# A change to a kernel

A Trainium2 kernel in raw Bass. Each change is traced through the code before it is run; then its result is given, and at the end why.

## The inputs

From the reference program:

~~~python
D_MODEL = 1024
BATCH = 1
SEQ = 1024
DEPTH = 1
DEC_BATCH = 8
DEC_SEQ = 4
PAST_LEN = 2048
PAGE_SIZE = 128
HEAD_DIM = 64
MIX_WIDTH = D_MODEL
DIFF_HEADS = MIX_WIDTH // (4 * HEAD_DIM)
DIFF_WIDTH = DIFF_HEADS * 2 * HEAD_DIM
DIL_WIDTH = MIX_WIDTH - DIFF_WIDTH
DIL_HEADS = DIL_WIDTH // HEAD_DIM
DIL_CONFIGS = ((128, 1), (512, 4), (2048, 16))
MAX_WINDOW = max(w for w, _ in DIL_CONFIGS)
PROJ_WIDTH = 3 * DIFF_WIDTH + 3 * DIL_WIDTH
ROPE_THETA = 10000.0
ATTN_SCALE = HEAD_DIM ** -0.5
Q_BLOCK = 128
N_KEYS = 128
N_EXPERTS = N_KEYS * N_KEYS
PEER_HEADS = 8
PEER_QDIM = 256
PEER_TOPK = 16
PEER_BLOCK = 128
NORM_EPS = 1e-6
SUBLN_EPS = 1e-5
NEG_INF = -1e30
kernel_name = "hymba_diffattn_dilated_peer_adaln_step"
_drawn_inputs = setup_inputs
def setup_inputs(seed: int = 0) -> dict:
    key = jax.random.key(seed)
    ks = jax.random.split(key, 24)
    f32 = jnp.float32
    n_pages = PAST_LEN // PAGE_SIZE
    n_used = DEC_BATCH * n_pages
    n_pool = n_used + max(1, n_used // 4)
    win_buf = min(MAX_WINDOW, PAST_LEN)
    def nrm(k, shape, s=1.0):
        return jax.random.normal(k, shape, f32) * s
    page_table = jax.random.permutation(ks[6], n_pool)[:n_used].reshape(DEC_BATCH, n_pages).astype(jnp.int32)
    return {
        "x_prompt": nrm(ks[0], (BATCH, SEQ, D_MODEL)),
        "x_sample": nrm(ks[1], (DEC_BATCH, DEC_SEQ, D_MODEL)),
        "cache_k_diff": nrm(ks[2], (DEPTH, n_pool, PAGE_SIZE, DIFF_HEADS, 2 * HEAD_DIM)),
        "cache_v_diff": nrm(ks[3], (DEPTH, n_pool, PAGE_SIZE, DIFF_HEADS, 2 * HEAD_DIM)),
        "state_k_win": nrm(ks[4], (DEPTH, DEC_BATCH, win_buf, DIL_HEADS, HEAD_DIM)),
        "state_v_win": nrm(ks[5], (DEPTH, DEC_BATCH, win_buf, DIL_HEADS, HEAD_DIM)),
        "page_table": page_table,
        "c_prompt": nrm(ks[7], (BATCH, D_MODEL)),
        "c_sample": nrm(ks[8], (DEC_BATCH, D_MODEL)),
        "ada_w": nrm(ks[9], (DEPTH, D_MODEL, 6 * D_MODEL), D_MODEL ** -0.5),
        "ada_b": nrm(ks[10], (DEPTH, 6 * D_MODEL), 0.01),
        "norm_attn_g": 1.0 + nrm(ks[11], (DEPTH, D_MODEL), 0.01),
        "norm_ffn_g": 1.0 + nrm(ks[12], (DEPTH, D_MODEL), 0.01),
        "w_in": nrm(ks[13], (DEPTH, D_MODEL, PROJ_WIDTH), D_MODEL ** -0.5),
        "w_o": nrm(ks[14], (DEPTH, MIX_WIDTH, D_MODEL), MIX_WIDTH ** -0.5),
        "diff_lambda": nrm(ks[15], (DEPTH, 4, HEAD_DIM), 0.1),
        "diff_subln_g": 1.0 + nrm(ks[16], (DEPTH, 2 * HEAD_DIM), 0.01),
        "peer_wq": nrm(ks[17], (DEPTH, D_MODEL, PEER_HEADS * PEER_QDIM), D_MODEL ** -0.5),
        "peer_keys": nrm(ks[18], (DEPTH, PEER_HEADS, 2, N_KEYS, PEER_QDIM // 2), (PEER_QDIM // 2) ** -0.5),
        "peer_u": nrm(ks[19], (DEPTH, N_EXPERTS, D_MODEL), D_MODEL ** -0.5),
        "peer_v": nrm(ks[20], (DEPTH, N_EXPERTS, D_MODEL), PEER_HEADS ** -0.5),
        "final_norm_g": 1.0 + nrm(ks[21], (D_MODEL,), 0.01),
    }
def setup_inputs(seed=0):
    import zlib
    import numpy as np
    out = dict(_drawn_inputs(seed))
    spreads = {}
    factors = {'ada_b': 3.217,
     'norm_attn_g': 6.442,
     'norm_ffn_g': 23.991,
     'diff_subln_g': 38.915,
     'final_norm_g': 29.862}
    for name, (base, spread) in spreads.items():
        noise = np.random.default_rng([zlib.crc32(name.encode()), seed]).standard_normal(out[name].shape)
        drawn = base * np.exp(spread * noise) if base else spread * noise
        out[name] = __import__('jax').numpy.asarray(drawn.astype(out[name].dtype))
    for name, factor in factors.items():
        out[name] = (out[name] * factor).astype(out[name].dtype)
    return out
~~~

## The kernel

This version passes the check below. Parts that the changes do not touch are left out, as marked.

~~~python
import math
from contextlib import ExitStack
import concourse.bass as bass
import numpy as np
from concourse import mybir
ACT = mybir.ActivationFunctionType
ALU = mybir.AluOpType
AX = mybir.AxisListType
F32 = mybir.dt.float32
F32R = mybir.dt.float32r
U32 = mybir.dt.uint32
I32 = mybir.dt.int32
ds = bass.ds
P = 128
D = 1024
KC = D // P
TP = 1024
NT = TP // P
NSEQ, SQ = 8, 4
TS = NSEQ * SQ
T = TP + TS
# ... lines 22 to 38 left out
ND = 5
DT = ND * P
NBD, WD = 2, DT // 2
GTK = T - DT
GP = NT - ND
STEPS = GP * P + TS
# ... lines 45 to 93 left out
def project(nc, io, keep):
# ... lines 95 to 101 left out
    BLOCKS = NMOD // PHASES
# ... lines 103 to 106 left out
    with ExitStack() as ctx:
# ... lines 108 to 176 left out
        def own_of(n):
            return slice(CUT * n, CUT * (n + 1))
# ... lines 179 to 182 left out
        def part(n):
            return slice(0, P) if tile(n) < NT else slice(P - TS, P)
# ... lines 185 to 190 left out
        with nc.Block() as block:
# ... lines 192 to 331 left out
            def _(pe):
# ... lines 333 to 350 left out
                def unit(n):
# ... lines 352 to 361 left out
                    cols = slice(i * P, (i + 1) * P) if i < NT else slice(T - P, T)
                    for k in range(KC):
# ... lines 364 to 367 left out
                        mm = split_product(nc, pj[:, n % BANKS], hi[:, k, cols], lo[:, k, cols], whi[:, gi % 2, k],
# ... lines 369 to 397 left out
            def _(v):
# ... lines 399 to 411 left out
                def scaled(n, k):
                    own = own_of(n)
                    if KC * n + k >= 2:
                        v.wait_ge(lo_done, KC * n + k - 1)
                    nc.vector.scalar_tensor_tensor(out=work[:, k % 2, own], in0=xT[:, k, own], scalar=keep.gs1[:, k, 0:1],
                                                   in1=rstd[:, own], op0=ALU.mult, op1=ALU.mult).then_inc(h_done, 1)
# ... lines 418 to 483 left out
                for n in range(2):
                    scaled(n, 0)
                    for k in range(KC):
                        if k + 1 < KC:
                            scaled(n, k + 1)
# ... lines 489 to 499 left out
            def _(pool):
                def low_w(m):
# ... lines 502 to 504 left out
                    ks_of = slice(half * HALF, (half + 1) * HALF)
# ... lines 506 to 519 left out
def load_pages(sp, io, keep, b):
    for p in range(PAGES):
        page = sp.value_load(keep.pages[0:1, b * PAGES + p:b * PAGES + p + 1], min_val=0,
                             max_val=io["kv_pages"].shape[0] - 1)
        sp.dma_start(keep.kv0[:, p], io["kv_pages"][ds(page, 1)].rearrange("a p n -> (a p) n")).then_inc(keep.kv0_in, 16)
def prompt_attn(nc, io, keep):
# ... lines 526 to 530 left out
    with ExitStack() as ctx:
# ... lines 532 to 559 left out
        win_out = [nc.alloc_semaphore(f"a_win_out{u}") for u in range(2)]
# ... lines 561 to 576 left out
        with nc.Block() as block:
            @block.sync
            def _(sp):
                sp.dma_start(bias[:], io["t_prompt_bias"]).then_inc(bias_in, 16)
                sp.dma_start(keep.pages[:], io["page_table"].rearrange("b g -> (b g)").unsqueeze(0)).then_inc(pages_in, 16)
                for j in range(CHUNKS):
                    g, c, u = j // CH, j % CH, j % 2
                    cols = slice(c * P, (c + 1) * P)
                    if j >= 2:
                        sp.wait_ge(turned, fill_qk[j - 2, 3] + 1)
                    for t in range(2):
                        sp.dma_start(qk[:, u, t], view[:, :, 3 * g + t, cols]).then_inc(qk_in[u], 16)
                    if j >= 2:
                        sp.wait_ge(mixed, NB * (j - 1))
                    sp.dma_start(vv[:, u], view[:, :, 3 * g + 2, cols]).then_inc(v_in[u], 16)
# ... lines 592 to 594 left out
            def _(pe):
# ... lines 596 to 606 left out
                def scores(t):
# ... lines 608 to 613 left out
                    for c0 in range(0, w, 512):
                        c1 = min(w, c0 + 512)
                        for s in range(2):
                            rows = slice(HD * s, HD * s + HD)
# ... lines 618 to 630 left out
                def mix(t):
# ... lines 632 to 637 left out
                    for k in range(i + 1):
# ... lines 639 to 641 left out
                        else:
                            for s in range(2):
                                rows = slice(HD * s, HD * s + HD)
# ... lines 645 to 736 left out
            def _(pool):
                with pool.Fori(0, WIN_SHARES // 2) as i:
                    for u in range(2):
                        copy_window(pool, io, "v", 2 * i + u).then_inc(win_out[u], 16)
                        pool.wait_ge(win_out[u], 16 * i + 16)
# ... lines 742 to 746 left out
def sample_attn(nc, io, keep):
# ... lines 748 to 753 left out
    with ExitStack() as ctx:
# ... lines 755 to 788 left out
        kv_in = [keep.kv0_in, nc.alloc_semaphore("s_kv1_in")]
# ... lines 790 to 810 left out
        with nc.Block() as block:
# ... lines 812 to 897 left out
            def _(v):
# ... lines 899 to 910 left out
                def unit(b, g):
                    u = 2 * b + g
                    col = slice(u, u + 1)
# ... lines 914 to 947 left out
                for c in range(CH):
# ... lines 949 to 953 left out
                    for s in range(2):
                        rows = slice(HD * s, HD * s + HD)
# ... lines 956 to 959 left out
            def _(act):
                for u in range(UNITS):
                    col = slice(u, u + 1)
# ... lines 963 to 973 left out
def mix_out(nc, io, keep):
    BLOCKS = (slice(DT, T), slice(0, WD), slice(WD, DT))
# ... lines 976 to 978 left out
    OWN = GP * P
    UNITS = NBL * KC
    HEADS = list(range(CH, KC)) + list(range(CH))
    with ExitStack() as ctx:
# ... lines 983 to 992 left out
        hr = sb("o_hr", [P, GP + 1, D])
# ... lines 994 to 1042 left out
        with nc.Block() as block:
            @block.sync
            def _(sp):
# ... lines 1046 to 1062 left out
                for b in range(NBL):
# ... lines 1064 to 1067 left out
                    if b == 1:
                        sp.wait_ge(h_rows, KC)
                        sp.dma_start(io["s_h"][0:GP].rearrange("g p d -> p g d"), hr[:, 0:GP]).then_inc(stored, 16)
                        for n in range(P // TS):
                            sp.dma_start(io["s_h"][GP, n * TS:(n + 1) * TS], hr[0:TS, GP]).then_inc(stored, 16)
                sp.wait_ge(stored, 16 * (2 * NBL + 1 + P // TS))
            @block.scalar
            def _(act):
# ... lines 1076 to 1101 left out
                def rows_away(k):
                    act.wait_ge(h_turned, k + 1)
                    cols = slice(k * P, (k + 1) * P)
                    pt = pB[:, bank_of(k)].rearrange("p (g n) -> p g n", n=P)
                    nc.scalar.activation(hr[:, 0:GP, cols], pt[:, 0:GP], ACT.Copy)
                    nc.scalar.activation(hr[0:TS, GP, cols], pt[0:TS, GP], ACT.Copy).then_inc(h_rows, 1)
# ... lines 1108 to 1161 left out
            def _(pe):
# ... lines 1163 to 1183 left out
                def turn(k):
# ... lines 1185 to 1190 left out
                    for g in range(GP):
                        nc.tensor.transpose(pt[:, g], hg[:, k % 2, g * P:(g + 1) * P], keep.ident[:])
                    nc.tensor.transpose(pt[0:TS, GP], late[:, k], keep.ident[:]).then_inc(h_turned, 1)
# ... lines 1194 to 1202 left out
                for c in range(CH):
                    for b in range(NBL):
# ... lines 1205 to 1207 left out
                        rows = slice(TS * c, TS * c + TS)
# ... lines 1209 to 1221 left out
            def _(v):
                def add(m):
# ... lines 1224 to 1232 left out
                    cols = slice(BLOCKS[b].start, BLOCKS[b].start + own(b))
                    nc.vector.scalar_tensor_tensor(out=row[:, cols], in0=pj[:, m % BANKS, 0:own(b)], scalar=gate[:, 0:1],
                                                   in1=row[:, cols], op0=ALU.mult, op1=ALU.add).then_inc(added, 1)
                def scaled(b, k):
                    m = KC * b + k
                    if m >= 2:
                        v.wait_ge(lo_done, m - 1)
                    if b == 0 and k >= 2:
                        v.wait_ge(hg_done, k - 1)
                    cols = slice(BLOCKS[b].start, BLOCKS[b].start + own(b))
                    nc.vector.scalar_tensor_tensor(out=part[:, m % 2, 0:own(b)], in0=keep.OT[:, place(k), cols],
                                                   scalar=keep.gs2[:, k, 0:1], in1=rstd[:, 0:own(b)], op0=ALU.mult,
                                                   op1=ALU.mult).then_inc(scaled_done, 1)
                def low(b, k):
                    m = KC * b + k
                    w = own(b)
                    v.wait_ge(scaled_done, m + 1)
                    v.wait_ge(hi_done, m + 1)
                    nc.vector.scalar_tensor_tensor(out=lo_of(b, k)[:, 0:w], in0=part[:, m % 2, 0:w],
                                                   scalar=keep.mod[:, SHIFT2 * KC + k, 0:1], in1=hi_of(b, k)[:, 0:w],
                                                   op0=ALU.add, op1=ALU.subtract).then_inc(lo_done, 1)
                def late_columns():
                    def seqs(ap):
                        return ap.rearrange("p k (b q) -> p k b q", b=NSEQ)
                    def each(vec):
                        return vec.unsqueeze(3).to_broadcast([P, vec.shape[1], NSEQ, SQ])
                    for n in (0, CH):
                        x = nc.vector.tensor_tensor(seqs(late[:, n:n + CH]), seqs(keep.OT[:, place(n):place(n) + CH, TP:T]),
                                                    each(keep.gs2[:, n:n + CH, 1:NCOND]), ALU.mult)
                    step(v, dve, x)
                    step(v, dve, nc.vector.tensor_tensor(late[:], late[:], rstd[:, OWN:GTK].unsqueeze(1)
                                                         .to_broadcast([P, KC, TS]), ALU.mult))
                    nc.vector.tensor_tensor(seqs(late[:]), seqs(late[:]),
                                            each(keep.mod[:, SHIFT2 * KC:(SHIFT2 + 1) * KC, 1:NCOND]), ALU.add
                                            ).then_inc(late_done, 1)
                    v.wait_ge(late_done, 1)
                step(v, dve, nc.vector.tensor_scalar(sub[:], keep.param[:, GSUB:GSUB + 1], (1.0 - LAM_INIT) / TS, None, ALU.mult))
                v.wait_ge(head_summed, CH)
                for b in range(NBL):
                    nc.vector.tensor_scalar(hrs[:, BLOCKS[b]], pB[:, b, 0:width(b)], 1.0 / P, SUBLN_EPS, ALU.mult, ALU.add
                                            ).then_inc(head_mean, 1)
                v.wait_ge(head_root, 1)
                nc.vector.reciprocal(hrs, hrs).then_inc(head_rstd, 1)
                for c in range(CH):
                    for b in range(NBL):
                        q = NBL * c + b
                        v.wait_ge(spread, q + 1)
                        head = keep.OT[:, c, BLOCKS[b]]
                        nc.vector.scalar_tensor_tensor(out=head, in0=head, scalar=sub[:], in1=pB[:, q % BANKS, 0:width(b)],
                                                       op0=ALU.mult, op1=ALU.mult).then_inc(normed, 1)
                for m in range(KC):
                    add(m)
                for b in range(NBL):
                    v.wait_ge(summed, KC * (b + 1))
                    nc.vector.tensor_scalar(rstd[:, 0:width(b)], pB[:, b, 0:width(b)], 1.0 / D, EPS, ALU.mult, ALU.add
                                            ).then_inc(mean_done, 1)
                    v.wait_ge(rooted, b + 1)
# ... lines 1290 to 1299 stand in the diff
                        nc.vector.tensor_tensor(keep.lo_g[:, :, OWN:GTK], late[:], keep.hi_g[:, :, OWN:GTK], ALU.subtract
                                                ).then_inc(late_lo, 1)
def split_product(nc, out, lhs_hi, lhs_lo, rhs_hi, rhs_lo, start, stop):
    nc.tensor.matmul(out, lhs_hi, rhs_hi, start=start, stop=False)
    nc.tensor.matmul(out, lhs_hi, rhs_lo, start=False, stop=False)
    return nc.tensor.matmul(out, lhs_lo, rhs_hi, start=False, stop=stop)
def peer_route(nc, io, keep):
    HALF = P // 2
    GT = 4
    SLOTS = 4
    BEST = 8
    NEAR, FEW = 4, 4
    CAND = NEAR * TOPK + (TOPK - NEAR) * FEW
    NGT = P // GT
    GROUPS = NGT // 2
    ORDER = list(range(ND, NT)) + list(range(ND)) + [NT]
    PLACE = {i: n for n, i in enumerate(ORDER)}
    WIDE = (GTK, DT)
    PER_TILE = WIN_SHARES // (ND - 1)
    COPY_EVERY = -(-NGT // PER_TILE)
    assert PER_TILE * (ND - 1) == WIN_SHARES and -(-NGT // COPY_EVERY) == PER_TILE
    with ExitStack() as ctx:
        def sb(name, shape, dt=F32):
            return ctx.enter_context(nc.sbuf_tensor(name, shape, dt))
        room = keep.OT[:].rearrange("p k t -> p (k t)")
        s, rest = (room[:, n * NHC * NK:(n + 1) * NHC * NK].rearrange("p (c n) -> p c n", n=NK) for n in range(2))
        hot1, hot2 = (room[:, n * NHC * NK:(n + 1) * NHC * NK].rearrange("p (s t n) -> p s t n", s=SLOTS, t=GT)
                      for n in range(2, 4))
        top = room[:, 4 * NHC * NK:4 * NHC * NK + NHC * TOPK].rearrange("p (c k) -> p c k", c=NHC)
        at = sb("r_at", [P, NHC, TOPK], U32)
        atf = at[:].bitcast(F32)
        sums = sb("r_sums", [P, PH, TOPK * TOPK])
        best = sb("r_best", [P, PH, TOPK])
        place = sb("r_place", [P, PH, TOPK], U32)
        part = sb("r_part", [P, 4, PH * TOPK], U32)
        partf = sb("r_partf", [P, 4, PH * TOPK])
        far = sb("r_far", [P, PH * TOPK])
        pick = sb("r_pick", [P, 3, PH * TOPK])
        den = sb("r_den", [P, PH])
        rden = sb("r_rden", [P, PH])
        pickT = sb("r_pickT", [P, 4, P])
        off = sb("r_off", [P, 2, 2, NK])
        second = sb("r_second", [P, SLOTS, GT])
        wh = sb("q_wh", [P, 2, KC, P], F32R)
        wl = sb("q_wl", [P, 2, KC, P], F32R)
        G = sb("r_G", [P, 2, NK, HALF])
        spare = G[:].rearrange("p h i t -> p (h i t)")
        wq = spare[:, 0:2 * D].rearrange("p (u k n) -> p u k n", u=2, k=KC)
        keysT = spare[:, 2 * D:2 * D + NHC * NK].rearrange("p (c n) -> p c n", c=NHC)
        at0 = 2 * D + NHC * NK
        qT = spare[:, at0:at0 + 2 * DT].rearrange("p (u t) -> p u t", u=2)
# ... lines 1351 to 1377 left out
        g_stored = keep.g_stored
        sample_done = nc.alloc_semaphore("r_sample_done")
# ... lines 1380 to 1387 left out
        with nc.Block() as block:
            @block.sync
            def _(sp):
# ... lines 1391 to 1400 left out
                for x in range(2 * NHC):
# ... lines 1402 to 1406 left out
                    if x < NHC:
                        sp.dma_start(io["s_s"][DT:TP, c].rearrange("(i p) n -> p i n", p=P), S[:, x % 2, 0:GP]
                                     ).then_inc(s_stored[x % 2], 16)
                        sp.dma_start(io["s_s"][TP:T, c], S[0:TS, x % 2, GP]).then_inc(s_stored[x % 2], 16)
# ... lines 1411 to 1421 left out
                def store(i):
                    for h in range(2):
                        sp.wait_ge(g_out, NGT * i + GROUPS * (h + 1))
                        sp.dma_start(gview[:, :, i * P + HALF * h:i * P + HALF * (h + 1)], G[:, h]).then_inc(g_stored[h], 16)
                for n in range(GP, len(ORDER)):
                    load(n)
                    if n >= GP + 2:
                        store(n - GP - 2)
                store(ND - 1)
            @block.vector
            def _(v):
                def rows(i, g):
# ... lines 1434 to 1436 left out
                    for t in range(GT - 1):
                        col = slice(GT * g + t, GT * g + t + 1)
# ... lines 1439 to 1441 left out
                def search(i, between):
# ... lines 1443 to 1464 left out
                    for a, b, lo, hi in ((slice(0, NEAR), TOPK, 0, NEAR * TOPK), (slice(NEAR, TOPK), FEW, NEAR * TOPK, CAND)):
# ... lines 1466 to 1525 left out
                def gather_list(i):
                    w, t = width(i), i - ND
                    wgt, scale = total(i)
                    idx = keep.g_idx[:, t * P:(t + 1) * P] if w == P else keep.s_idx[:]
# ... lines 1530 to 1533 left out
                    else:
                        x.then_inc(sample_done, 1)
# ... lines 1536 to 1539 left out
                    else:
                        x.then_inc(sample_done, 1)
# ... lines 1542 to 1568 left out
            def _(act):
                def scores_away(x):
# ... lines 1571 to 1577 left out
                    else:
                        nc.scalar.activation(S[:, u, 0:GP], pS[:, u, 0:GP], ACT.Copy)
                        nc.scalar.activation(S[0:TS, u, GP], pS[0:TS, u, GP], ACT.Copy).then_inc(s_out, 1)
# ... lines 1581 to 1583 left out
                        act.wait_ge(scored, x - 1)
                    if x >= NHC:
                        nc.scalar.activation(qT[:, x % 2].rearrange("p (b w) -> p b w", b=NBD), pq[:, x % 2, :, 0:WD],
                                             ACT.Copy).then_inc(q_out, 1)
                    else:
                        nc.scalar.activation(qT[:, x % 2, 0:GTK], pq[:, x % 2, 0, 0:GTK], ACT.Copy).then_inc(q_out, 1)
                def exps(i):
                    w, n = width(i), PLACE[i]
                    act.wait_ge(shifted, n + 1)
                    nc.scalar.activation(pick[0:w, 2], pick[0:w, 2], ACT.Exp).then_inc(exp_done, 1)
                for x in range(2 * NHC):
                    queries_away(x)
                    if x:
                        scores_away(x - 1)
                    if x in (NHC + 6, NHC + 11):
                        exps(ND if x == NHC + 6 else ND + 1)
                scores_away(2 * NHC - 1)
                exps(ND + 2)
                def make(i, g):
                    u = g % SLOTS
                    col = slice(GT * g + GT - 1, GT * g + GT)
                    for n in range(2):
                        x = nc.scalar.activation(off[:, n, g % 2], keep.iota[:], ACT.Abs, scale=-1.0, bias=pickT[:, n, col])
                    x.then_inc(off_done, 1)
                    act.wait_ge(off_done, NGT * i + g + 1)
                    if NGT * i + g >= SLOTS:
                        act.wait_ge(spread, NGT * i + g - SLOTS + 1)
                    nc.scalar.activation(hot1[:, u, GT - 1], off[:, 0, g % 2], ACT.Relu, scale=pickT[:, 3, col],
                                         bias=pickT[:, 2, col])
                    nc.scalar.activation(hot2[:, u, GT - 1], off[:, 1, g % 2], ACT.Relu, scale=-1.0,
                                         bias=keep.ones[:, 0:1]).then_inc(last_done, 1)
                def leave(i, g):
                    h, at = g // GROUPS, GT * (g % GROUPS)
                    act.wait_ge(spread, NGT * i + g + 1)
                    if i:
                        act.wait_ge(g_stored[h], 16 * i)
                    nc.scalar.activation(G[:, h, :, at:at + GT], pG[:, g % SLOTS].rearrange("p t i -> p i t"),
                                         ACT.Copy).then_inc(g_out, 1)
                for i in range(ND):
                    exps(i)
                    act.wait_ge(pick_out, i + 1)
                    for g in range(SLOTS):
                        make(i, g)
                    for g in range(NGT):
                        leave(i, g)
                        if g + SLOTS < NGT:
                            make(i, g + SLOTS)
                        if i < ND - 1 and g % COPY_EVERY == 0:
                            copy_window(act, io, "k", PER_TILE * i + g // COPY_EVERY).then_inc(keep.win_out, 16)
                        if i == ND - 1 and g == NGT - SLOTS:
                            exps(NT)
# ... lines 1635 to 1641 stand in the diff
                for x in range(2 * NHC):
                    u = x % 2
                    pool.wait_ge(wq_in[u], 16 * (x // 2) + 16)
                    if x >= 2:
                        pool.wait_ge(queried, x - 1)
                    nc.gpsimd.tensor_copy(wh[:, u], wq[:, u]).then_inc(hi_done, 1)
                    pool.wait_ge(hi_done, x + 1)
                    nc.gpsimd.tensor_tensor(wl[:, u], wq[:, u], wh[:, u], ALU.subtract).then_inc(lo_done, 1)
                for i in range(ND):
                    pool.wait_ge(pick_out, i + 1)
                    for q in range(NGT // SLOTS):
                        g0 = SLOTS * q
                        done = NGT * i + g0
                        if done:
                            pool.wait_ge(hot2_done, done)
                        nc.gpsimd.tensor_copy(second[:].rearrange("p s t -> p (s t)"),
                                              pickT[:, 1, GT * g0:GT * (g0 + SLOTS)]).then_inc(second_done, 1)
                        pool.wait_ge(second_done, NGT // SLOTS * i + q + 1)
                        for u in range(SLOTS):
                            if done + u >= SLOTS:
                                pool.wait_ge(spread, done + u - SLOTS + 1)
                            for t in range(GT - 1):
# ... lines 1664 to 1669 stand in the diff
                    u = x % 2
                    pe.wait_ge(lo_done, x + 1)
                    if x >= 2:
                        pe.wait_ge(q_out, x - 1)
                    if x < NHC:
                        for k in range(KC):
                            mm = split_product(nc, pq[:, u, 0, 0:GTK], wh[:, u, k], wl[:, u, k], keep.hi_g[:, k],
                                               keep.lo_g[:, k], k == 0, k == KC - 1)
                    else:
                        for b in range(NBD):
                            cols = slice(b * WD, (b + 1) * WD)
                            for k in range(KC):
                                mm = split_product(nc, pq[:, u, b, 0:WD], wh[:, u, k], wl[:, u, k], keep.hi_d[:, k, cols],
                                                   keep.lo_d[:, k, cols], k == 0, k == KC - 1)
                    mm.then_inc(queried, 1)
                def scores(x):
                    u, c = x % 2, x % NHC
                    pe.wait_ge(q_out, x + 1)
                    if x >= NHC:
                        pe.wait_ge(s_out, x)
                    elif x >= 2:
                        pe.wait_ge(s_out, x - 1)
                    for i in range(ND if x >= NHC else GP + 1):
                        w = P if x >= NHC or i < GP else TS
                        mm = nc.tensor.matmul(pS[0:w, u if i < 4 else 2, i % 4], qT[:, u, i * P:i * P + w], keysT[:, c],
                                              start=True, stop=True)
                    mm.then_inc(scored, 1)
                pe.wait_ge(keys_in, 16)
                for x in range(2 * NHC):
                    queries(x)
                    if x:
                        scores(x - 1)
                scores(2 * NHC - 1)
                for i in range(ND):
                    pe.wait_ge(picked, i + 1)
                    for n in range(3):
                        x = nc.tensor.transpose(pp[:, n * P:(n + 1) * P], pick[:, n], keep.ident[:])
                    x.then_inc(pick_turned, 1)
                    for g in range(NGT):
                        u, done = g % SLOTS, NGT * i + g
                        pe.wait_ge(hot1_done, done + 1)
                        pe.wait_ge(hot2_done, done + 1)
                        pe.wait_ge(last_done, done + 1)
                        if done >= SLOTS:
                            pe.wait_ge(g_out, done - SLOTS + 1)
                        else:
                            pe.wait_ge(q_out, 2 * NHC)
                        for t in range(GT):
                            x = nc.tensor.matmul(pG[:, u, t], hot2[:, u, t], hot1[:, u, t], start=True, stop=True)
                        x.then_inc(spread, 1)
CQ = 4
NQ = NK // CQ
# ... lines 1722 to 1725 left out
def peer_experts(nc, io, keep):
    with ExitStack() as ctx:
# ... lines 1728 to 1777 left out
        NR = 2 * STEPS // NQ
        assert NR * NQ == 2 * STEPS
# ... lines 1780 to 1784 left out
        def dots_of(j):
            return None if j and j % 2 == 0 else (j + 1) // 2 if j + 1 < 2 * STEPS else None
        def sums_of(j):
            return (j // 2 - 1 if j and j % 2 == 0 else STEPS - 1 if j == 2 * STEPS - 1 else None)
        def row(view, c):
            return view[ds(c, 1)].rearrange("a e d -> (a e) d")
        def tile_of(s):
            return min(s // P, GP)
        def first_of(s):
            return s % P == 0 and s // P <= GP
        def last_of(s):
            return s == STEPS - 1 or (s % P == P - 1 and s // P < GP)
        with nc.Block() as block:
            @block.sync
            def _(sp):
                for u in range(2):
                    sp.dma_start(vv[:, u], vview[u]).then_inc(v_in[u], 16)
                for n in range(2):
                    sp.wait_ge(keep.g_stored[n], 16 * ND)
# ... lines 1804 to 1815 left out
            def _(pe):
                pe.sem_inc(p_done, 2)
                pe.sem_inc(added, SUMS)
                def dot(i, c):
                    pe.wait_ge(ul_done, CQ * i + c + 1)
                    for b in range(NBD):
                        m = NBD * c + b
                        pe.wait_ge(p_done, DOTS * i + m + 1)
                        cols = slice(b * WD, (b + 1) * WD)
                        for k in range(KC):
                            x = split_product(nc, pa[:, m % 2, 0:WD], uh[:, c % 2, k], ul[:, c % 2, k],
                                              keep.hi_d[:, k, cols], keep.lo_d[:, k, cols], k == 0, k == KC - 1)
                        x.then_inc(dotted, 1)
                def out(i):
                    pe.wait_ge(vl_done, CQ * i + CQ)
                    for b in range(NBD):
                        cols = slice(b * WD, (b + 1) * WD)
                        pe.wait_ge(pl_done, DOTS * i + NBD * (CQ - 2) + b + 1)
                        for k in range(KC):
                            n = KC * b + k
                            pe.wait_ge(added, OUTS * i + n + 1)
                            for c in range(CQ):
                                if k == 0 and c == CQ - 1:
                                    pe.wait_ge(pl_done, DOTS * i + NBD * (CQ - 1) + b + 1)
                                x = split_product(nc, po[:, n % SUMS, 0:WD], vh[:, c, k * P:(k + 1) * P],
                                                  vl[:, c, k * P:(k + 1) * P], ph[:, c, cols], pl[:, c, cols],
# ... lines 1842 to 1848 left out
            def _(act):
# ... lines 1850 to 1870 left out
                def h_copy(t):
                    act.wait_ge(h_in, 16 * t + 16)
                    nc.scalar.activation(h[:], hrow, ACT.Copy).then_inc(h_ready, 1)
                    if t < GP:
                        act.wait_ge(h_ready, t + 1)
                        h_load(t + 1)
                def weigh(s):
                    r = slice(s % RING, s % RING + 1)
# ... lines 1879 to 1882 left out
                def gathers(i, slot):
                    for j in share(slot):
                        s = dots_of(NR * i + j)
                        if s is not None:
                            weigh(s)
                            if last_of(s) and s < STEPS - 1:
# ... lines 1889 to 1916 left out
                act.wait_ge(grow_out, 16 * (GP + 1))
            @block.vector
            def _(v):
# ... lines 1920 to 1945 left out
                        s = sums_of(NR * i + j)
                        if s is not None:
                            row_sum(s)
                def weigh(i, m):
                    n = DOTS * i + m
                    c, b = m // NBD, m % NBD
                    cols = slice(b * WD, (b + 1) * WD)
                    ops = share(m)
                    v.wait_ge(g_in[c % 2], 16 * ((CQ * i + c) // 2) + 16)
                    v.wait_ge(gelu_done, n + 1)
                    nc.vector.tensor_tensor(act_out[:, m % 2], pa[:, m % 2, 0:WD], G[:, c % 2, cols], ALU.mult).then_inc(p_done, 1)
                    gathers(i, ops[:1])
                    v.wait_ge(ph_done, n + 1)
                    nc.vector.tensor_tensor(pl[:, c, cols], act_out[:, m % 2], ph[:, c, cols], ALU.subtract).then_inc(pl_done, 1)
                    gathers(i, ops[1:])
                def add(i, n):
                    b, k = n // KC, n % KC
                    cols = slice(b * WD, (b + 1) * WD)
                    v.wait_ge(summed, OUTS * i + n + 1)
                    if i:
                        v.wait_ge(added, OUTS * (i - 1) + n + 1 + SUMS)
                        x = nc.vector.tensor_tensor(acc[:, k, cols], po[:, n % SUMS, 0:WD], acc[:, k, cols], ALU.add)
                    else:
                        x = nc.vector.tensor_copy(acc[:, k, cols], po[:, n % SUMS, 0:WD])
                    x.then_inc(added, 1)
                for i in range(NQ):
                    for m in range(DOTS):
                        weigh(i, m)
                    for n in range(OUTS):
                        add(i, n)
                        gathers(i, share(DOTS + n))
            @block.gpsimd
            def _(pool):
                def low_u(c):
                    pool.wait_ge(uh_done, c + 1)
                    nc.gpsimd.tensor_tensor(ul[:, c % 2], uu[:, c % 2], uh[:, c % 2], ALU.subtract).then_inc(ul_done, 1)
                def low_v(c):
                    pool.wait_ge(vh_done, c + 1)
                    nc.gpsimd.tensor_tensor(vl[:, c % CQ], vv[:, c % 2], vh[:, c % CQ], ALU.subtract).then_inc(vl_done, 1)
                def gather(s):
                    if s >= RING:
                        pool.wait_ge(row_added, s - RING + 1)
                    nc.gpsimd.indirect_dma_start(uv[:, s % RING], None, io["peer_uv"],
                                                 bass.IndirectOffsetOnAxis(ap=keep.g_idx[:, s:s + 1], axis=0),
                                                 ).then_inc(uv_in[s % RING], 16)
                def gathers(i, slot):
                    for j in share(slot):
                        s = sums_of(NR * i + j)
                        if s is not None and s + RING < STEPS:
                            gather(s + RING)
                low_u(0)
# ... lines 1997 to 2003 stand in the diff
                    for m in range(DOTS):
                        if m % NBD == 1 and m // NBD < 2:
                            low_u(CQ * i + 2 + m // NBD)
                        if m in V_AT:
                            low_v(CQ * i + V_AT.index(m))
                        gathers(i, m)
                    for n in range(OUTS):
                        if n in (0, 2) and i + 1 < NQ:
                            low_u(CQ * (i + 1) + n // 2)
                        gathers(i, DOTS + n)
def finish(nc, io, keep):
    with ExitStack() as ctx:
        def sb(name, shape, dt=F32):
            return ctx.enter_context(nc.sbuf_tensor(name, shape, dt))
        xT = sb("f_xT", [P, KC, T])
        sq = sb("f_sq", [P, 2, T])
        rstd = sb("f_rstd", [P, T])
        y = sb("f_y", [P, 2, D])
        small = sb("f_small", [P, KC, TS])
        rows = sb("f_rows", [P, GP + 1, D])
        gsel = sb("f_gsel", [P, TS])
        pg = ctx.enter_context(nc.psum_tensor("f_pg", [P, 2, 512], F32))
        ps = ctx.enter_context(nc.psum_tensor("f_ps", [P, NBK, 512], F32))
        pt = ctx.enter_context(nc.psum_tensor("f_pt", [P, 2, 512], F32))
        x_in = nc.alloc_semaphore("f_x_in")
        rows_in = nc.alloc_semaphore("f_rows_in")
        rows_turned = nc.alloc_semaphore("f_rows_turned")
        added = nc.alloc_semaphore("f_added")
        squared = nc.alloc_semaphore("f_squared")
        summed = nc.alloc_semaphore("f_summed")
        mean_done = nc.alloc_semaphore("f_mean_done")
        rooted = nc.alloc_semaphore("f_rooted")
        normed = nc.alloc_semaphore("f_normed")
        turned = nc.alloc_semaphore("f_turned")
        y_out = [nc.alloc_semaphore(f"f_y_out{n}") for n in range(2)]
        stored = [nc.alloc_semaphore(f"f_stored{n}") for n in range(2)]
        dve = Steps(nc, "f_dve")
        GF = NMOD + 2 * KC
        def y_rows(i):
            return io["y_prompt"][0, i * P:(i + 1) * P, :] if i < NT else io["y_sample"].rearrange("b q d -> (b q) d")
        with nc.Block() as block:
            @block.sync
            def _(sp):
                sp.dma_start(rows[:], io["s_go"].rearrange("g p d -> p g d")).then_inc(rows_in, 16)
                sp.dma_start(gsel[:], io["t_gsel"]).then_inc(rows_in, 16)
                sp.dma_start(xT[:], io["s_x"]).then_inc(x_in, 16)
                for i in range(NT + 1):
                    for n in range(2):
                        sp.wait_ge(y_out[n], i + 1)
                    sp.dma_start(y_rows(i), y[0:(P if i < NT else TS), i % 2]).then_inc(stored[i % 2], 16)
                for n in range(2):
                    sp.wait_ge(stored[n], 16 * ((NT + 2 - n) // 2))
                sp.wait_ge(keep.win_out, 16 * WIN_SHARES)
            @block.vector
            def _(v):
                v.wait_ge(x_in, 16)
                for k in range(KC):
# ... lines 2061 to 2064 left out
                    step(v, dve, nc.vector.tensor_tensor(by_seq(small[:, k]), by_seq(pg[:, k % 2, GP * P:GTK]),
                                                         seq_bcast(gate[:, 1:NCOND]), ALU.mult))
                    nc.vector.tensor_tensor(xT[:, k, TP:T], xT[:, k, TP:T], small[:, k], ALU.add)
                    nc.vector.scalar_tensor_tensor(out=xT[:, k, DT:TP], in0=pg[:, k % 2, 0:GP * P], scalar=gate[:, 0:1],
# ... lines 2069 to 2101 left out
            def _(pe):
                pe.wait_ge(rows_in, 32)
                def turn_rows(k):
                    if k >= 2:
                        pe.wait_ge(added, k - 1)
                    cols = slice(k * P, (k + 1) * P)
                    for g in range(GP):
                        nc.tensor.transpose(pg[:, k % 2, g * P:(g + 1) * P], rows[:, g, cols], keep.ident[:])
                    nc.tensor.matmul(pg[:, k % 2, GP * P:GTK], rows[:, GP, cols], gsel[:], start=True, stop=True
# ... lines 2111 to 2127 left out
                            pe.wait_ge(y_out[n], i)
                        for k in range(4):
                            x = nc.tensor.transpose(pt[0:w, n, k * P:(k + 1) * P], xT[:, 4 * n + k, i * P:i * P + w],
                                                    keep.ident[:])
                        x.then_inc(turned, 1)
def key_value_tables(inputs):
    def turned(k):
        n = k.shape[:-3]
        k = k.reshape(n + (P, CH, P))
        return np.moveaxis(k, -3, -1).swapaxes(-3, -2).reshape(n + (P, GROUP))
    k, v = (np.asarray(inputs[n])[0] for n in ("cache_k_diff", "cache_v_diff"))
    pages = np.concatenate([turned(k), v.reshape(len(v), P, GROUP)], axis=2)
    k, v = (np.asarray(inputs[n])[0].reshape(NSEQ, PAGES, P, 2 * CH, HD) for n in ("state_k_win", "state_v_win"))
    state = np.concatenate([turned(k), v.reshape(NSEQ, PAGES, P, GROUP)], axis=3)
    return pages, np.ascontiguousarray(state.swapaxes(1, 2))
class Keep:
    pass
def run_stage(nc, io, keep, stage):
    before = nc.snapshot_sems()
    stage(nc, io, keep)
    nc.clear_and_free_semaphores(nc.allocated_since(before))
    nc.all_engine_barrier()
def build(nc, io):
    keep = Keep()
    with ExitStack() as ctx:
        def sb(name, shape, dt=F32):
            return ctx.enter_context(nc.sbuf_tensor(name, shape, dt))
        keep.ident = sb("k_ident", [P, P])
        keep.ones = sb("k_ones", [P, P])
        keep.iota = sb("k_iota", [P, NK])
        keep.param = sb("k_param", [P, NMOD + 3 * KC + 1])
        keep.mod = sb("k_mod", [P, NMOD, NCOND])
        keep.gs1 = sb("k_gs1", [P, KC, NCOND])
        keep.gs2 = sb("k_gs2", [P, KC, NCOND])
        keep.neglam = sb("k_neglam", [P, 1])
        keep.halves = sb("k_halves", [P, 2])
        keep.sign = sb("k_sign", [P, 2])
        keep.OT = sb("k_OT", [P, KC, T])
        keep.kv0_in = nc.alloc_semaphore("k_kv0_in")
        run_stage(nc, io, keep, project)
        with nc.sbuf_tensor("k_pages", [1, NSEQ * PAGES], I32) as keep.pages, \
                nc.sbuf_tensor("k_kv0", [P, PAGES, 2 * GROUP], F32) as keep.kv0:
            for stage in (prompt_attn, sample_attn):
                run_stage(nc, io, keep, stage)
        room = keep.OT[:].rearrange("p k t -> p (k t)")
        keep.acc = room[:, 0:KC * DT].rearrange("p (k t) -> p k t", k=KC)
        keep.rest = room[:, KC * DT:KC * T]
        keep.hi_d = sb("k_hi_d", [P, KC, DT], F32R)
        keep.lo_d = sb("k_lo_d", [P, KC, DT], F32R)
        keep.g_idx = sb("k_g_idx", [P, STEPS], I32)
        keep.g_w = sb("k_g_w", [P, STEPS])
        keep.s_idx = sb("k_s_idx", [TS, PH * TOPK], I32)
# ... lines 2180 to 2185 stand in the diff
            keep.lo_g = few.enter_context(nc.sbuf_tensor("k_lo_g", [P, KC, GTK], F32R))
            for stage in (mix_out, peer_route):
# ... lines 2188 to 2194 stand in the diff
OUTPUTS = {
    "y_prompt": (1, TP, D), "y_sample": (NSEQ, SQ, D),
    "k_diff_prompt": (1, 1, TP, 4, 128), "v_diff_prompt": (1, 1, TP, 4, 128),
    "k_win_prompt": (1, 1, TP, 8, 64), "v_win_prompt": (1, 1, TP, 8, 64),
    "k_diff_sample": (1, NSEQ, SQ, 4, 128), "v_diff_sample": (1, NSEQ, SQ, 4, 128),
    "k_win_sample": (1, NSEQ, PAST, 8, 64), "v_win_sample": (1, NSEQ, PAST, 8, 64),
}
SCRATCH = {"s_proj": (T, PROJ), "s_x": (P, KC, T), "s_s": (T, NHC, NK), "s_g": (NK, NK, DT),
           "s_h": (GP + 1, P, D), "s_go": (GP + 1, P, D)}
def kernel(**inputs):
    import concourse.bacc as bacc
    from concourse.bass_utils import run_bass_kernel_spmd
    nc = bacc.Bacc("TRN2", target_bir_lowering=False, num_devices=1)
    arrays = {name: np.ascontiguousarray(inputs[name]) for name in INPUTS} | host_tables()
    x = np.concatenate([np.asarray(inputs["x_prompt"])[0], np.asarray(inputs["x_sample"]).reshape(TS, D)])
    arrays["wo_t"] = np.ascontiguousarray(np.asarray(inputs["w_o"])[0].reshape(KC, P, KC, P).transpose(2, 1, 0, 3))
    arrays["x_t"] = np.ascontiguousarray(x.T.reshape(KC, P, T).swapaxes(0, 1))
    wq, keys = np.asarray(inputs["peer_wq"])[0], np.asarray(inputs["peer_keys"])[0]
    arrays["wq_t"] = np.ascontiguousarray(wq.reshape(KC, P, NHC, P).transpose(2, 1, 0, 3))
    arrays["keys_t"] = np.ascontiguousarray(keys.reshape(NHC, NK, P).transpose(2, 0, 1))
    arrays["kv_pages"], arrays["kv_state"] = key_value_tables(inputs)
    u, v = inputs["peer_u"][0], inputs["peer_v"][0]
    arrays["peer_ut"] = np.ascontiguousarray(np.asarray(u).reshape(NK, NK, KC, P).transpose(0, 3, 2, 1))
    arrays["peer_uv"] = np.concatenate([np.asarray(u), np.asarray(v)], axis=1)
    io = {name: nc.dram_tensor(name, a.shape, mybir.dt.from_np(a.dtype), kind="ExternalInput").ap()
          for name, a in arrays.items()}
    for name, shape in OUTPUTS.items():
        io[name] = nc.dram_tensor(name, shape, F32, kind="ExternalOutput").ap()
    for name, shape in SCRATCH.items():
        io[name] = nc.dram_tensor(name, shape, F32).ap()
    build(nc, io)
    got = run_bass_kernel_spmd(nc, [arrays], core_ids=[0]).results[0]
    return tuple(got[name] for name in OUTPUTS)
~~~

## The check

Each version is built for the chip and then run in the instruction-level simulator with its race detector on. The run must end, and the outputs must be finite and agree with the reference within bounds. A version can fail by a data race, a semaphore race, a deadlock, NaN or inf, wrong values, a read of memory that it has not written, or a refusal by the build. The simulator fills memory that was never written with NaN and refuses most reads of bytes that still belong to an earlier tile.

## Change 1, to the kernel above

~~~diff
--- before.py
+++ after.py
@@ -1290,10 +1290,12 @@
                     step(v, dve, nc.vector.reciprocal(rstd[:, 0:width(b)], rstd[:, 0:width(b)]))
                     if b == 0:
                         late_columns()
+                    scaled(b, 0)
                     for k in range(KC):
-                        scaled(b, k)
                         if b + 1 < NBL:
                             add(KC * (b + 1) + k)
+                        if k + 1 < KC:
+                            scaled(b, k + 1)
                         low(b, k)
                     if b == 0:
                         v.wait_ge(late_hi, 1)
@@ -1635,7 +1637,6 @@
                 act.wait_ge(sample_done, 2)
                 for n in range(P // TS):
                     cols = slice(n * TS, (n + 1) * TS)
-                    act.dma_start(keep.g_idx[cols, GP * P:STEPS], keep.s_idx[:, cols]).then_inc(keep.spread_out, 16)
                     act.dma_start(keep.g_w[cols, GP * P:STEPS], keep.s_w[:, cols]).then_inc(keep.spread_out, 16)
             @block.gpsimd
             def _(pool):
@@ -1664,6 +1665,10 @@
                                 x = nc.gpsimd.tensor_scalar(hot2[:, u, t], keep.iota[:], second[:, u, t:t + 1], None,
                                                             ALU.is_equal)
                             x.then_inc(hot2_done, 1)
+                pool.wait_ge(sample_done, 1)
+                for n in range(P // TS):
+                    cols = slice(n * TS, (n + 1) * TS)
+                    pool.dma_start(keep.g_idx[cols, GP * P:STEPS], keep.s_idx[:, cols]).then_inc(keep.idx_out, 16)
             @block.tensor
             def _(pe):
                 def queries(x):
@@ -1997,7 +2002,8 @@
                 low_u(1)
                 for n in range(2):
                     pool.wait_ge(keep.g_stored[n], 16 * ND)
-                pool.wait_ge(keep.spread_out, 2 * 16 * (P // TS))
+                pool.wait_ge(keep.spread_out, 16 * (P // TS))
+                pool.wait_ge(keep.idx_out, 16 * (P // TS))
                 for s in range(RING):
                     gather(s)
                 for i in range(NQ):
@@ -2180,6 +2186,7 @@
         keep.s_w = sb("k_s_w", [TS, PH * TOPK])
         keep.g_stored = [nc.alloc_semaphore(f"k_g_stored{n}") for n in range(2)]
         keep.spread_out = nc.alloc_semaphore("k_spread_out")
+        keep.idx_out = nc.alloc_semaphore("k_idx_out")
         keep.win_out = nc.alloc_semaphore("k_win_out")
         with ExitStack() as few:
             keep.hi_g = few.enter_context(nc.sbuf_tensor("k_hi_g", [P, KC, GTK], F32R))
@@ -2188,7 +2195,7 @@
                 run_stage(nc, io, keep, stage)
         for stage in (peer_experts, finish):
             run_stage(nc, io, keep, stage)
-        nc.clear_and_free_semaphores(keep.g_stored + [keep.spread_out, keep.win_out, keep.kv0_in])
+        nc.clear_and_free_semaphores(keep.g_stored + [keep.spread_out, keep.idx_out, keep.win_out, keep.kv0_in])
 INPUTS = ["x_prompt", "x_sample", "state_k_win", "state_v_win", "page_table",
           "c_prompt", "c_sample", "ada_w", "ada_b", "norm_attn_g", "norm_ffn_g", "w_in", "diff_lambda",
           "diff_subln_g", "final_norm_g"]
~~~

### Trace

1. The diff, hunk by hunk.
- Hunk 1 (`mix_out`, vector): `scaled(b, 0)` moves before the k loop; trip k now issues `add`, `scaled(b, k + 1)`, `low(b, k)`. Touches `part[:, m % 2]`, `keep.OT`, `rstd`, `lo_done`, `hg_done`, `scaled_done`, `hi_done`, `added`.
- Hunk 2 (`peer_route`, scalar): the four DMAs `s_idx` → `g_idx[cols, GP * P:STEPS]` leave the ACT queue; `spread_out` loses four increments of 16.
- Hunk 3 (`peer_route`, gpsimd): the same four DMAs issue from Pool after `pool.wait_ge(sample_done, 1)`, counting on the new `keep.idx_out`.
- Hunk 4 (`peer_experts`, gpsimd): one wait becomes two, `spread_out` and `idx_out`, each at `16 * (P // TS)`.
- Hunks 5 and 6 (`build`): `idx_out` is allocated and later freed.

2. Constants: P = 128, TS = 32, P // TS = 4, KC = 8, GP = 3, STEPS = 384 + 32 = 416, NBL = 3 from the three `BLOCKS`.

3. Hunk 1, slot reuse of `part`. Question: does the earlier `scaled` overwrite a slot that `low` or ScalarE still reads? With m = 8b + k, `scaled` waits `lo_done >= m - 1` for m >= 2, which means low(m − 2) is complete, the last vector reader of slot m % 2.
- b = 0: scaled(0) writes slot 0, add(8), scaled(1) writes slot 1, low(0) reads slot 0.
- Trip k = 1: add(9), scaled(2) waits `lo_done >= 1`, given by low(0), issued a trip earlier; it writes slot 0; low(1) reads slot 1.
- Trip k = 4, b = 1: scaled(13) waits `lo_done >= 12`, low(11), issued in trip k = 3.
- Trip k = 7: no `scaled`; low(7). For b = 1, scaled(8) waits `lo_done >= 7` and scaled(9) waits `lo_done >= 8`, both already issued.
- Last: scaled(23) waits `lo_done >= 22`, low(21), issued the trip before.
`low` waits `hi_done >= m + 1` before it runs, so the hi copy of that slot is finished once `lo_done` counts it.

4. The second wait, `if b == 0 and k >= 2: v.wait_ge(hg_done, k - 1)`. Question: can it now block on something later in the vector queue? scaled(0, k + 1) needs `hg_done >= k`, the hg step of index k − 1, and it now stands before low(0, k). A cycle needs hg(k − 1) to depend on low(k) or later. Everything up to low(k − 1), scaled(k) and add(8 + k) is already issued. The lines that increment `hg_done` and `hi_done` are left out. `turn(k)` reads `hg[:, k % 2]` and `late[:, k]`, and `late_columns()` still precedes `scaled(0, 0)`, so `late_done` is raised before any such wait. No cycle appears in the printed lines.

5. Order against `add`. Old order: scaled(k), add(next, k), low(k), scaled(k + 1). New order: scaled(k), add(next, k), scaled(k + 1), low(k). Only scaled(k + 1) and low(k) swap; every `add` keeps its place between the same two `scaled` calls. The swapped pair: scaled(k + 1) writes slot (m + 1) % 2 and reads `OT` and `rstd`; low(k) reads slot m % 2 and `hi_of`, writes `lo_of`. These are disjoint. `low` keeps `v.wait_ge(scaled_done, m + 1)` for its same-engine read, and `scaled_done` still counts 0 to 23 in order. The read of `rstd` by scaled(b, 0) follows the `step` on the reciprocal, or `late_columns`, which ends on `v.wait_ge(late_done, 1)`. The last reader of `rstd` for block b, scaled(b, 7), is covered by the wait in low(b, 7) before the next block's mean is written.

6. Hunk 3, the read of `s_idx`. Question: is `s_idx` written when `sample_done` reaches 1? In `gather_list`, `idx = keep.g_idx[...] if w == P else keep.s_idx[:]` is followed by the first `x.then_inc(sample_done, 1)` (line 1535), and a second follows at line 1541. The instructions themselves, lines 1530 to 1533 and 1536 to 1539, are left out. The printed layout places the first increment directly after the `idx` definition, which fits the index write, with the weight second. The old ACT wait for 2 covered both.

7. Can different increments meet `wait_ge(sample_done, 1)`? Both sit in the vector block, only in the `else` branch for the sample tile, so the total is 2. The Trainium skill, page "PSUM — Partial Sum Buffer", states that the VectorE queue is strict FIFO and that an update attached to an engine instruction fires on its completion. The page "VectorE: DVE Perf Modes" warns that a following DVE op can read stale data without a semaphore; that concerns the next op's read, whereas here the reader waits on the attached increment. The value 1 comes from the first of two instructions on one in-order queue, unlike two DMAs on one semaphore.

8. Deadlock on the new Pool wait. It is the last wait in the Pool block, after all `hot2_done` increments (5 × 32 = 160) and the `hi_done`, `lo_done` steps. The sample tile's list needs `exps(NT)`, which ACT issues at i = 4, g = 28, after `leave(4, 28)` with `spread >= 157`. That needs `hot2_done >= 157`, which Pool issues before reaching the new wait. Only the four moved DMAs sit behind it in this stage's Pool block.

9. Legality and shape of the moved DMA. Source `s_idx[:, cols]` is [32, 32] I32 out of [32, PH * TOPK = 128]; destination `g_idx[cols, 384:416]` is [32, 32] I32. Both are SBUF, no cast, no transpose, partitions in dim 0. The four destinations cover partitions 0–31, 32–63, 64–95, 96–127, each once, and are disjoint from the vector writes to columns 0:384. The Trainium skill, page "DMA: Bandwidth & Descriptors", lists direct DMAs from GpSimd as SWDGE and asks for a dedicated semaphore that is 0 at first use; `idx_out` is new and only these four DMAs raise it.

10. Counts in hunk 4. `spread_out`: four `g_w` DMAs × 16 = 64, waited at 64. `idx_out`: four × 16 = 64, waited at 64. Each wait is the full total, so no partial count meets it. The reader of `g_idx` is `gather(s)` on Pool, `ap=keep.g_idx[:, s:s + 1]`, and the first `gather` follows both waits; columns 384 to 415 are read at s >= 384. Readers of `g_w` remain behind the `spread_out` wait through the gathers. Other waits on `spread_out` could lie in omitted lines of `peer_experts`; none is printed.

11. Lifetime. `idx_out` is allocated in `build` before `run_stage` takes its snapshot, so the stage's clear leaves it. `s_idx` and `g_idx` live in the outer context, so the DMAs touch live tensors. The final clear follows the Pool wait for 64 and two barriers. `sample_done` is cleared at the end of `peer_route`, after its block; Pool's wait sits inside that block. One added semaphore is small against the 256 on the core, of which some are reserved.

12. Weighing. No fault follows from the printed lines. The riskiest new access is Pool's DMA read of `s_idx` under `pool.wait_ge(sample_done, 1)`, closed by the first `x.then_inc(sample_done, 1)` if it sits on the index write. Next is the unseen `hg_done` producer. The forecast is a pass.

Verdict before the run: it passes the check (chance of passing: 82 in 100).

### Result

The version passed the check. It also gave the right result on a Trainium2 chip.

## Why change 1 passed

A near version failed with a semaphore race:

~~~text
SemaphoreRace: Activation (I-14530) increments semaphore 103:k_spread_out from 64 to 80 and is not ordered after Pool (I-18195)'s wait for it >= 64, which can be met by Pool (I-15455) (incremented it to 16), Pool (I-15456) (incremented it to 32), Pool (I-15457) (incremented it to 48), Pool (I-15458) (incremented it to 64) and also by Pool (I-15456) (incremented it to 32), Pool (I-15457) (incremented it to 48), Pool (I-15458) (incremented it to 64) and this update: on hardware the wait may pass after either.
~~~

From that version to this one:

~~~diff
--- before.py
+++ after.py
@@ -1669,5 +1669,5 @@
                 for n in range(P // TS):
                     cols = slice(n * TS, (n + 1) * TS)
-                    pool.dma_start(keep.g_idx[cols, GP * P:STEPS], keep.s_idx[:, cols]).then_inc(keep.spread_out, 16)
+                    pool.dma_start(keep.g_idx[cols, GP * P:STEPS], keep.s_idx[:, cols]).then_inc(keep.idx_out, 16)
             @block.tensor
             def _(pe):
@@ -2003,5 +2003,6 @@
                 for n in range(2):
                     pool.wait_ge(keep.g_stored[n], 16 * ND)
-                pool.wait_ge(keep.spread_out, 2 * 16 * (P // TS))
+                pool.wait_ge(keep.spread_out, 16 * (P // TS))
+                pool.wait_ge(keep.idx_out, 16 * (P // TS))
                 for s in range(RING):
                     gather(s)
@@ -2186,4 +2187,5 @@
         keep.g_stored = [nc.alloc_semaphore(f"k_g_stored{n}") for n in range(2)]
         keep.spread_out = nc.alloc_semaphore("k_spread_out")
+        keep.idx_out = nc.alloc_semaphore("k_idx_out")
         keep.win_out = nc.alloc_semaphore("k_win_out")
         with ExitStack() as few:
@@ -2194,5 +2196,5 @@
         for stage in (peer_experts, finish):
             run_stage(nc, io, keep, stage)
-        nc.clear_and_free_semaphores(keep.g_stored + [keep.spread_out, keep.win_out, keep.kv0_in])
+        nc.clear_and_free_semaphores(keep.g_stored + [keep.spread_out, keep.idx_out, keep.win_out, keep.kv0_in])
 INPUTS = ["x_prompt", "x_sample", "state_k_win", "state_v_win", "page_table",
           "c_prompt", "c_sample", "ada_w", "ada_b", "norm_attn_g", "norm_ffn_g", "w_in", "diff_lambda",
~~~

The weak place was the completion count of the four `s_idx` → `g_idx` DMAs, now issued from Pool. `.then_inc(keep.idx_out, 16)` keeps it right: only these four raise `idx_out` (4 × 16 = 64), and the four `g_w` DMAs on ACT raise `spread_out` to 64. So `pool.wait_ge(keep.idx_out, 16 * (P // TS))` and its twin each wait for a full total.

The rule fits the message: an increment that a wait does not count but that can stand in for one that it counts must be ordered after that wait or after the increments that it counts. The Trainium skill, page "DMA: Bandwidth & Descriptors", agrees: DMAs in flight on one semaphore can fill each other's count.

In the near version both queues raised `k_spread_out`. Pool's I-15455 to I-15458 give 64, and ACT's I-14530, likely a `g_w` DMA, can stand in for one of them. The message names a Pool wait (I-18195) at 64, while Pool's printed wait on that semaphore is `2 * 16 * (P // TS)` = 128, the full total. No printed `wait_ge` of the near version waits for it at 64, the total of Pool's own four DMAs. The kernel before the change also counted all eight DMAs on `spread_out`, but all came from ACT and the printed wait was the full 128. The near version on a chip: not run.

The trace in hindsight. Step 9 decided it: "`idx_out` is new and only these four DMAs raise it". Step 10's full-total test would alone have cleared the near version too, whose printed wait of 128 was also the total.

Steps 6 and 7 rested on left-out lines, placing the first `sample_done` increment on the `s_idx` write. Step 4 lacked the `hg_done` producer, step 3 the `hi_done` producer, and step 10 the printed path to the `g_w` readers. The pass settles these for the simulator: no race behind `pool.wait_ge(sample_done, 1)` and no cycle through `hg_done`. The chip run separately gave the right result.

To carry over. When some DMAs that share a completion semaphore move to the GpSimd queue, check that they count on a semaphore of their own, with each wait at the full total of its DMAs, or with each increment that a wait does not count ordered after that wait or after the increments that it counts. A shared semaphore with a printed wait at the full total was still reported as a race here.
